# Adaptive-norm mixer stack: attention, Fourier, convolution, gated recurrence, gated attention

A Trainium2 kernel in Tile, and a series of changes to it. Each change is traced through the code, then its result is given.

The residual stream stays in SBUF as `xT`, eight blocks of 128 channels by 256 tokens, and passes through an attention and Fourier mixer, a gated FFN, a convolution module, a second FFN, a gated recurrence and a gated attention. `Weights` streams weight chunks by DMA into `raw` tiles, splits each half into a high and a low F32R part, and `project` multiplies both parts on PE into one-bank PSUM tiles that ACT and V evacuate. The norms use `Sums`, which adds squares on V and PE, and `spread`, which copies a per-token column to all 128 rows. Modulation vectors are computed in the gaps, on PE by `pump` or on V by `dve_tick`, in the order of `MV_ORDER`. PE, SP and Pool keep program order, and dependencies between tiles order the remaining work.

## The inputs

The reference program's inputs, by name, type and shape:

~~~text
x: float32 [1, 256, 1024]
c: float32 [1, 1024]
ctx: float32 [1, 256, 1024]
c_ctx: float32 [1024]
ada_w: float32 [2, 1024, 6144]
ada_b: float32 [2, 6144]
mix_norm_g: float32 [2, 1024]
ffn_norm_g: float32 [2, 1024]
ffn_w1: float32 [2, 1024, 2816]
ffn_w3: float32 [2, 1024, 2816]
ffn_w2: float32 [2, 2816, 1024]
ev_w_in: float32 [1, 1024, 2560]
ev_lambda_q1: float32 [1, 64]
ev_lambda_k1: float32 [1, 64]
ev_lambda_q2: float32 [1, 64]
ev_lambda_k2: float32 [1, 64]
ev_subln_g: float32 [1, 128]
ev_fourier_w: float32 [1, 4, 64, 64]
ev_w_out: float32 [1, 1024, 1024]
od_pw1_w: float32 [1, 1024, 2048]
od_pw1_b: float32 [1, 2048]
od_dw_w: float32 [1, 31, 1024]
od_dw_b: float32 [1, 1024]
od_ln_g: float32 [1, 1024]
od_ln_b: float32 [1, 1024]
od_pw2_w: float32 [1, 1024, 1024]
od_pw2_b: float32 [1, 1024]
final_g: float32 [1024]
c_2: float32 [1, 1024]
mod_w_2: float32 [2, 1024, 3072]
mod_b_2: float32 [2, 3072]
norm_g_2: float32 [2, 1024]
rg_w_in_2: float32 [1, 1024, 2048]
rg_conv_w_2: float32 [1, 4, 1024]
rg_conv_b_2: float32 [1, 1024]
rg_w_a_2: float32 [1, 4, 256, 256]
rg_b_a_2: float32 [1, 1024]
rg_w_x_2: float32 [1, 4, 256, 256]
rg_b_x_2: float32 [1, 1024]
rg_lambda_2: float32 [1, 1024]
rg_w_out_2: float32 [1, 1024, 1024]
kv_norm_g_2: float32 [1024]
kv_mod_w_2: float32 [1024, 2048]
kv_mod_b_2: float32 [2048]
w_kv_2: float32 [1024, 2048]
att_w_in_2: float32 [1, 1024, 2048]
att_w_out_2: float32 [1, 1024, 1024]
final_norm_g_2: float32 [1024]
~~~

## The kernel

This version passes the check below. Parts that the changes do not touch are left out, as marked.

~~~python
import math
from contextlib import ExitStack, contextmanager
import numpy as np
import concourse.bacc as bacc
import concourse.bass as bass
import concourse.tile as tile
from concourse import mybir
from concourse.bass_utils import run_bass_kernel_spmd
F32 = mybir.dt.float32
F32R = mybir.dt.float32r
AF = mybir.ActivationFunctionType
OP = mybir.AluOpType
AX = mybir.AxisListType
D = 1024
KT = 8
S = 256
FF = 2816
NF = FF // 256
EPS = 1e-6
HD = 6
TAPS = 31
HALO = TAPS // 2
NEG = -1e30
COLS = {}
# ... lines 25 to 36 left out
NCOLS = _layout()
def _constants():
# ... lines 39 to 55 left out
    quad = np.tile(np.eye(32, dtype=np.float32), (4, 1))
# ... lines 57 to 70 left out
    col = np.tile(np.arange(64, dtype=np.float32), S // 64)
    a32 = np.concatenate([row[:, None] * inv, col[:, None] * inv], axis=-1).astype(np.float32)
    cos = np.tile(np.cos(a32).T, (4, 1)).astype(np.float32)
    sin = np.tile(np.sin(a32).T, (4, 1)).astype(np.float32)
    one_col = np.zeros((128, 64), np.float32)
    one_col[:, 32] = 1.0
    cb = np.concatenate([perm, cos, sin, ct, st, cc, sc, one_col], axis=1)
    return np.ascontiguousarray(ca), np.ascontiguousarray(cb)
CB_OFF = {"perm": (0, 128), "cos": (128, 256), "sin": (384, 256), "ct": (640, 512), "st": (1152, 512),
          "cc": (1664, 128), "sc": (1792, 128), "one_col": (1920, 64)}
NCB = 1984
SEG = {n: i for i, n in enumerate((
    "a0.sh1", "a0.sc1", "a0.g1", "a0.sh2", "a0.sc2", "a0.g2", "a1.sh1", "a1.sc1", "a1.g1", "a1.sh2", "a1.sc2",
    "a1.g2", "m0.sh", "m0.sc", "m0.g", "m1.sh", "m1.sc", "m1.g", "kv.sh", "kv.sc"))}
MV_ORDER = [("dve", "a0.g1"), ("dve", "a0.sh2"), ("dve", "a0.sc2"),
            ("dve", "a0.g2"), ("dve", "a1.sh1"), ("dve", "a1.sc1"), ("dve", "a1.g1"), ("dve", "a1.sh2"),
            ("pe", "a1.sc2"), ("dve", "m0.sh"), ("pe", "a1.g2"), ("dve", "m0.sc"), ("dve", "kv.sh"),
            ("dve", "kv.sc"), ("dve", "m0.g"), ("pe", "m1.sh"), ("pe", "m1.sc"), ("pe", "m1.g")]
class Weights:
    RAW = 3
    def __init__(self, rawp, hlp, load, split):
        self.rawp, self.load_, self.split_ = rawp, load, split
        self.slots = [("h", hlp)] * 5
        self.chunks, self.raws, self.halves, self.held = [], {}, {}, []
        self.loaded = self.done = self.used = 0
    def add(self, kind, src):
        self.chunks.append((kind, src))
    def load(self, n=1):
        while n and self.loaded < min(len(self.chunks), self.done // 2 + self.RAW):
            raw = self.rawp.tile([128, 2048], F32, name="raw", tag="raw")
            self.load_(raw, self.chunks[self.loaded][1])
            self.raws[self.loaded] = raw
            self.loaded += 1
            n -= 1
    def ahead(self, n=9):
        while n and self.slots and self.done < 2 * self.loaded:
            c, j = divmod(self.done, 2)
            kind = self.chunks[c][0]
            raw = self.raws[c]
            a = 8 if kind != "rows" else 4
            if kind == "cols":
                v = raw.rearrange("p (k m) -> p k m", k=8)[:, :, 128 * j:128 * j + 128]
            else:
                v = raw[:, 1024 * j:1024 * j + 1024].rearrange("p (k m) -> p k m", k=a)
            slot = self.slots.pop(0)
            if slot[0] == "mvp":
                t = slot[1].tile([128, 2, 1024], F32R, name="mvp", tag="mvp")
                hi, lo = [t[:, i].rearrange("p (k m) -> p k m", k=a) for i in range(2)]
            else:
                hi, lo = [slot[1].tile([128, a, 1024 // a], F32R, name=slot[0] + t, tag=slot[0] + t)
                          for t in ("hi", "lo")]
            self.last = self.split_(v, hi, lo)
            self.halves[self.done] = (hi, lo, slot)
            self.done += 1
            n -= 1
            if j:
                del self.raws[c]
            self.load(self.RAW)
    def get(self, n=1):
        self.slots += self.held
        self.load(self.RAW)
        self.ahead()
        out = [self.halves.pop(self.used + i) for i in range(n)]
        self.held = [x[2] for x in out]
        self.used += n
        return [x[:2] for x in out]
def body(ctx, tc, A):
    nc = tc.nc
    V, ACT, G, SP, PE = nc.vector, nc.scalar, nc.gpsimd, nc.sync, nc.tensor
    ET = mybir.EngineType
    ctx.enter_context(tc.manual_schedule(engines={ET.PE, ET.SP, ET.Pool}))
    consts = ctx.enter_context(tc.tile_pool(name="consts", bufs=1))
    rawp = ctx.enter_context(tc.tile_pool(name="rawp", bufs=3))
    hlp = ctx.enter_context(tc.tile_pool(name="hlp", bufs=5))
    mvp = ctx.enter_context(tc.tile_pool(name="mvp", bufs=3))
    wk = ctx.enter_context(tc.tile_pool(name="wk", bufs=2))
    psm = ctx.enter_context(tc.tile_pool(name="psm", bufs=3, space=bass.MemoryType.PSUM))
    psa = ctx.enter_context(tc.tile_pool(name="psa", bufs=4, space=bass.MemoryType.PSUM))
    psv = ctx.enter_context(tc.tile_pool(name="psv", bufs=1, space=bass.MemoryType.PSUM))
    cols = consts.tile([128, NCOLS], F32, name="cols")
    SP.dma_start(cols, A["cols"])
    ca = consts.tile([128, 428], F32, name="ca")
    G.dma_start(ca, A["ca"])
    xT = consts.tile([128, KT, S], F32, name="xT")
    SP.dma_start(xT, A["xT"])
    def col(name, i=0, n=1):
        o = COLS[name][0] + i
        return cols[:, o:o + n]
    def cview(name):
        o, n = COLS[name]
        return cols[:, o:o + n]
# ... lines 162 to 167 left out
    eps = consts.tile([128, 1], F32, name="eps")
    V.memset(eps, EPS)
    onesd = consts.tile([128, 128], F32, name="onesd")
    V.memset(onesd, 1.0 / D)
    def mm_tile():
        return psm.tile([128, 512], F32, name="mm", tag="mm")
    def acc_tile():
        return psa.tile([128, 512], F32, name="acc", tag="acc")
    def tmp(name="t", w=256, pool=None, bufs=2):
        return (pool or wk).tile([128, w], F32, name=name, tag=f"{name}{w}", bufs=bufs)
    sc = consts.tile([128, 24], F32, name="sc")
    ACT.activation(sc, cols[:, 0:24], AF.Silu)
    st0 = consts.tile([128, KT, 32], F32, name="st0")
    V.tensor_copy(st0[:, :, 0:16], sc[:, 0:8, None].to_broadcast([128, 8, 16]))
    V.tensor_copy(st0[:, :, 16:32], sc[:, 8:16, None].to_broadcast([128, 8, 16]))
    mods = consts.tile([128, len(SEG), 8], F32, name="mods")
    modc = consts.tile([128, 2, 8], F32, name="modc")
# ... lines 185 to 195 left out
    def mv_load(n=9):
        while n and mv.free and mv.loaded < len(mv.chunks):
# ... lines 198 to 201 left out
            w = pool.tile([128, 2, 1024], F32, name=name, tag=name)
# ... lines 203 to 212 left out
    def mv_done():
        mv.free.append(mv.tiles.pop(mv.used)[1])
        mv.used += 1
        mv_load()
    def mv_finish(s, ps):
        row = wk.tile([128, 256], F32, name="mvrow", tag="mvrow", bufs=1)
# ... lines 219 to 228 left out
        mv.todo.insert(0, out)
    def tick():
        if mv.todo:
            mv.todo.pop(0)()
    def flush():
        while mv.todo:
            tick()
    def mod(name):
        if SEG[name] not in mv.ready:
            flush()
        assert SEG[name] in mv.ready, name
        return mods[:, SEG[name]]
    def pump(n, ready=False):
        for _ in range(n):
            w, s, q = mv_next("pe")
            if q == 0:
                if not ready:
                    flush()
                mv.ps = psv.tile([128, 256], F32, name="mvps", tag="mvps")
            o = 0 if s < 12 else 16
            for kk in range(2):
                k = 2 * q + kk
                st = sc[:, o + k:o + k + 1].to_broadcast([128, 32])
                for g in range(4):
                    PE.matmul(mv.ps[32 * g:32 * g + 32], st, w[:, kk, 256 * g:256 * g + 256],
                              start=(k == 0), stop=(k == KT - 1), skip_group_check=True, tile_position=(0, 32 * g))
            mv_done()
            if q == 3:
                ps = mv.ps
                mv.todo.append(lambda: mv_finish(s, ps))
    def dve_tick(n):
        mv.due += n
        while mv.due >= 2:
            mv.due -= 2
            if mv.used >= mv.stop or mv.chunks[mv.used][0] != "dve":
                mv.due = 0
                return
            w, s, q = mv_next("dve")
            kk = mv.op
            k = 2 * q + kk
            o = 0 if s < 12 else 16
            c = sc[:, o + k:o + k + 1]
            if k == 0:
                while mv.pending >= mv.room:
                    tick()
                mv.acc = mv.accp.tile([128, 1024], F32, name="vacc", tag="vacc", bufs=mv.room)
            with later():
                if k == 0:
                    V.tensor_scalar(mv.acc, w[:, kk], c, None, op0=OP.mult)
                else:
                    V.scalar_tensor_tensor(out=mv.acc, in0=w[:, kk], scalar=c, in1=mv.acc,
                                           op0=OP.mult, op1=OP.add)
            mv.op = (mv.op + 1) % 2
            if mv.op == 0:
                mv_done()
                if q == 3:
                    mv.pending += 1
                    def sums(acc=mv.acc, s=s):
                        mv.pending -= 1
                        ps = psv.tile([128, 256], F32, name="mvps", tag="mvps")
                        for g in range(4):
                            PE.matmul(ps[32 * g:32 * g + 32], ones[:, 0:32], acc[:, 256 * g:256 * g + 256],
                                      start=True, stop=True, skip_group_check=True, tile_position=(0, 32 * g))
                        mv_finish(s, ps)
                    mv.todo += [lambda: None] * mv.lag + [sums]
    crit = []
    @contextmanager
    def later():
        with ExitStack() as st:
            for i in crit:
                st.enter_context(tc.issue_after(i))
            yield
    def gain(name, scale, g):
        t = consts.tile([128, KT], F32, name=name)
        V.scalar_tensor_tensor(out=t, in0=scale, scalar=1.0, in1=g, op0=OP.add, op1=OP.mult)
        return t
    def load(raw, src):
        SP.dma_start(raw.rearrange("p (a b) -> p a b", a=src.shape[1]), src if len(src.shape) == 3 else
                     src.rearrange("p a b -> p (a b)"))
# ... lines 308 to 312 left out
    W = Weights(rawp, hlp, load, split)
# ... lines 314 to 356 left out
    def mm3(pss, whls, xhl, ks=range(KT), xs=None, bank=1, before=None):
        n = len(ks)
        for i, k in enumerate(ks):
            if before:
                before(k)
            for b, (ps, whl) in enumerate(zip(pss, whls)):
                mm3k(ps, whl, xhl, k, k, i == 0 and b % bank == 0, i == n - 1, xs)
    def hilo(hi, lo, t, bias=None):
        if bias is None:
            a = ACT.activation(hi, t, AF.Copy)
            b = V.tensor_tensor(out=lo, in0=t, in1=hi, op=OP.subtract)
        else:
            a = ACT.activation(hi, t, AF.Identity, bias=bias)
            b = V.scalar_tensor_tensor(out=lo, in0=t, scalar=bias, in1=hi, op0=OP.add, op1=OP.subtract)
        return [a.ins, b.ins]
    def project(nblocks, hl, evac, first=2, hook=None, ks=range(KT), before=None, n=0, accs=range(3)):
        while n < nblocks:
            m = first if n == 0 else 1
            ws = W.get(m)
            crit.clear()
            w = hl[0].shape[2]
            pss = [(acc_tile() if n + i in accs else mm_tile())[:, 0:w] for i in range(m)]
            mm3(pss, ws, hl, ks, before=before if n == 0 else None)
            for i in range(m):
                evac(n + i, pss[i])
                if hook:
                    hook(n + i)
            tick()
            n += m
    class Sums:
        def __init__(self, n=1, dve=0, weights=None, to=None):
            self.ps = None
            self.n, self.pend, self.count, self.at, self.dve, self.acc = n, [], 0, 0, dve, None
            self.w, self.to = weights, to
        def add(self, *ts):
            if self.count < self.dve:
                if self.acc is None:
                    self.acc = ts
                else:
                    to = self.acc if self.to is None else self.to
                    for o, a, t in zip(to, self.acc, ts):
                        V.tensor_tensor(out=o, in0=a, in1=t, op=OP.add)
                    self.acc = to
                if self.count == self.dve - 1:
                    self.pend.append(self.acc)
            else:
                self.pend.append(ts)
            self.count += 1
        def square(self, x):
            sq = tmp("sa", bufs=2) if self.count == 0 and self.dve else tmp("sq", bufs=4)
            ACT.activation(sq, x, AF.Square)
            self.add(sq)
        def pe(self):
            self.ps = self.ps or mm_tile()
            last = KT - max(self.dve - 1, 0) - 1
            for ts in self.pend:
                for i, t in enumerate(ts):
                    for j in range(2):
                        o = self.ps[:, 2 * i + j:2 * i + j + 1] if self.w is None else self.ps[:, j:j + 3:2]
                        r = onesd[:, 0:1] if self.w is None else self.w[:, self.at]
                        PE.matmul(o, t[:, 128 * j:128 * j + 128], r,
                                  start=(self.at == 0 and i + j == 0), stop=(self.at == last), skip_group_check=True)
                self.at += 1
            self.pend = []
    def spread(v, room=acc_tile):
        n = v.shape[1]
        dg = wk.tile([128, 4, 128], F32, name="dg", tag="dg", bufs=1)[:, 0:n]
        for j in range(n):
            V.tensor_scalar(dg[:, j], ident, v[:, j:j + 1], None, op0=OP.mult)
        ps = room()[:, 0:128 * n]
        PE.matmul(ps, ones, dg.rearrange("p a b -> p (a b)"), start=True, stop=True)
        return ps
    def small(n=2):
        return wk.tile([128, n], F32, name="sm", tag=f"sm{n}", bufs=4)
    dum = consts.tile([128, 1], F32, name="dum")
    def warm(n):
        ps = mm_tile()
        for _ in range(n):
            PE.matmul(ps[:, 0:128], onesd, onesd, start=True, stop=True)
    def preload(func):
        tc.keep_in_program_order(ACT.activation(dum, eps, func))
    def inverse(sums):
        r = small()
        ACT.activation(r, sums.ps[:, 0:2], AF.Sqrt, bias=eps)
        V.reciprocal(r, r)
        return r
    def rstd(sums, fillers=0):
        sums.pe()
        pump(fillers)
        return spread(inverse(sums))
    hn = []
    def htile():
        pool = hn[0]
        hn.reverse()
        hh = pool.tile([128, KT, S + 2], F32R, name="hhi", tag="hhi")
        hl = pool.tile([128, KT, S + 2], F32R, name="hlo", tag="hlo")
        return hh[:, :, 0:S], hl[:, :, 0:S], hh, hl
    def modulated(x, rb, gn, sh, hl, ks=range(KT)):
        hi, lo = hl[:2]
        for k in ks:
# ... lines 457 to 460 left out
    class Raw:
        def __init__(self, g, sh, hl=None):
            self.g, self.sh = g, sh
            self.hl = hl or htile()[2:]
# ... lines 465 to 468 left out
        def add(self, n):
            hi, lo = self.hl
            g = self.g[:, n:n + 1]
            a = ACT.activation(hi[:, n, 0:S], xT[:, n], AF.Identity, scale=g)
            b = V.scalar_tensor_tensor(out=lo[:, n, 0:S], in0=xT[:, n], scalar=g, in1=hi[:, n, 0:S],
                                       op0=OP.mult, op1=OP.subtract)
            crit[:] = [a.ins, b.ins]
        def products(self, sums, chain=inverse, rooms=(acc_tile, acc_tile, acc_tile, acc_tile), at=(3, 4)):
            ws = W.get(4)
            crit.clear()
            pss = [room()[:, 0:S + 2] for room in rooms]
            def before(k):
                if k == at[0]:
                    sums.pe()
                    self.r = chain(sums)
                if k == at[1]:
                    self.rb = spread(self.r, mm_tile)
                    self.rs = tmp("sa", bufs=2)
                    ACT.activation(self.rs, self.rb, AF.Copy)
            mm3(pss, ws, self.hl, before=before)
            return pss
        def normed(self):
            h = htile()
            crit[:] = modulated(xT, self.rb, self.g, self.sh, h)
            return h
        def settle(self, ps):
# ... lines 495 to 498 left out
            return t, b
    def residual(ps, n, gate):
        V.scalar_tensor_tensor(out=xT[:, n], in0=ps, scalar=gate[:, n:n + 1], in1=xT[:, n],
                               op0=OP.mult, op1=OP.add)
    def residual_project(hl, gate, raw=None, ks=range(KT), before=None):
        sums = Sums(1, KT)
        def evac(n, ps):
            residual(ps, n, gate)
            sums.square(xT[:, n])
            if raw:
                raw.add(n)
        preload(AF.Sqrt)
        project(KT, hl, evac, 4, None, ks, before, 0, range(4 if before else 3))
        return sums
    def ffn(fp, raw, pss, gate, cols2, hook, following):
# ... lines 514 to 546 left out
        for f in range(NF):
            gh = fp.tile([128, 2, 256], F32R, name="gh", tag="gh", bufs=2)
            gl = fp.tile([128, 2, 256], F32R, name="gl", tag="gl", bufs=2)
            def evac(j, ps):
                s = tmp("fs")
                ACT.activation(s, ps[:, 0:256], AF.Silu)
                g = tmp("fg")
                V.tensor_tensor(out=g, in0=s, in1=ps[:, 256:512], op=OP.mult)
                hilo(gh[:, j], gl[:, j], g)
# ... lines 556 to 585 left out
    with ExitStack() as p1:
        l0 = p1.enter_context(tc.tile_pool(name="l0", bufs=1, reuse_waits="tile"))
        ksb = l0.tile([128, HD * 512], F32, name="ksb", tag="ksb").rearrange("p (a b) -> p a b", a=HD)
        qz = l0.tile([128, HD * 512], F32, name="qz", tag="qz").rearrange("p (a c b) -> p a c b", a=HD, c=2)
        fsb = l0.tile([128, 2, 256], F32, name="fsb")
        fw = l0.tile([128, 2, 128], F32, name="fw")
        vsb = l0.tile([128, 3072], F32, name="vsb", tag="vsb").rearrange("p (a b) -> p a b", a=4)
        cb = l0.tile([128, KT * (S + 2)], F32, name="cb", tag="cb")
        def cbv(name):
            o, n = CB_OFF[name]
            return cb[:, o:o + n]
# ... lines 597 to 603 left out
        with ExitStack() as p0:
            cxp = p0.enter_context(tc.tile_pool(name="cxp", bufs=1, reuse_waits="tile"))
            hh = cxp.tile([128, KT, 512], F32R, name="h0hi")
            hl_ = cxp.tile([128, KT, 512], F32R, name="h0lo")
            raws = [rawp.tile([128, 2048], F32, name="raw", tag="raw") for _ in range(3)]
            W.held = [W.slots.pop(0) for _ in range(5)]
            whl = [[p.tile([128, KT, 128], F32R, name=n + t, tag=n + t) for t in ("hi", "lo")] for n, p in W.held]
# ... lines 611 to 613 left out
            def arrive(j):
                for i in range(2):
                    mvt[j, i] = mvp.tile([128, 2, 1024], F32, name="mvp", tag="mvp").rearrange(
# ... lines 617 to 622 left out
            def adaln(j, between=None):
                ps = psv.tile([128, 256], F32, name="mvps", tag="mvps")
# ... lines 625 to 631 left out
                mrow[j] = wk.tile([128, 256], F32, name="mvrow", tag="mvrow", bufs=1)
# ... lines 633 to 663 left out
            gx = consts.tile([128, KT], F32, name="gx")
            gc = consts.tile([128, KT], F32, name="gc")
# ... lines 666 to 689 left out
            def constants():
                ACT.activation(le, le, AF.Exp)
                lam = l0.tile([128, 1], F32, name="lam")
                V.scalar_tensor_tensor(out=lam, in0=le[:, 0:1], scalar=0.2, in1=le[:, 1:2], op0=OP.add, op1=OP.subtract)
                e = consts.tile([128, 8], F32, name="e")
                z = consts.tile([128, 8], F32, name="z")
                z2 = consts.tile([128, 8], F32, name="z2")
                pz = consts.tile([128, 8], F32, name="pz")
                sp4 = consts.tile([128, 8], F32, name="sp4")
# ... lines 699 to 712 left out
                hb = consts.tile([128, 2, 8], F32, name="hb")
# ... lines 714 to 717 left out
            def key(h, ps):
                kr = cT[:, h]
                ACT.activation(kr, ps[:, 256:512], AF.Copy)
                ACT.activation(ksb[:, h, 0:256], ps[:, 0:256], AF.Copy)
                pend.append((kr, [(0, 128, ksb[:, h, 256:512])]))
            pk = [acc_tile() for _ in range(4)] + [mm_tile()]
            activations(0)
            lp = l0.tile([128, 2], F32, name="lp")
# ... lines 726 to 728 left out
            le = l0.tile([128, 2], F32, name="le")
# ... lines 730 to 757 left out
            def ropes(n=2):
                while pend and n:
                    rope(*pend.pop(0))
                    n -= 1
            ps = mm_tile()
            mm3([ps], W.get(1), (hh, hl_))
            ropes()
            key(HD - 1, ps)
            dve_tick(3)
            for h in range(HD):
                ps = mm_tile()[:, 0:256]
                mm3([ps], W.get(1), (hh, hl_), xs=slice(256, 512))
                ropes()
                kr = cT[:, (HD + h) % KT]
                ACT.activation(kr, ps, AF.Copy)
                pend.append((kr, [(0, 64, qz[0:64, h, 0]), (64, 128, qz[64:128, h, 1])]))
                tick()
                dve_tick(3)
            def rows(ws, tb, hh, hl_):
                ps = mm_tile()[:, 0:256]
                ts = slice(128 * tb, 128 * tb + 128)
                for k in range(KT):
                    hi, lo = ws[k // 4]
# ... lines 781 to 784 left out
            for c in range(4):
                ws = W.get(2)
                for tb in (range(4) if c < 3 else range(2, 4)):
                    ps = rows(ws, tb, hh, hl_)
                    ropes()
                    if c < 3:
                        ACT.activation(vsb[:, tb, 256 * c:256 * c + 256], ps, AF.Copy)
                    else:
                        ACT.activation(fsb[:, tb - 2], ps, AF.Copy)
                    tick()
                    dve_tick(2)
            while mv.used < mv.stop:
                dve_tick(1)
            flush()
        with ExitStack() as p2:
            at = p2.enter_context(tc.tile_pool(name="at", bufs=2, reuse_waits="tile"))
            mv.accp, mv.room, mv.stop, mv.lag = at, 1, 12, 0
            osb = at.tile([128, HD, 256], F32, name="osb", tag="osb", bufs=1)
            pss = psv.tile([128, 256], F32, name="mvps", tag="mvps")[:, 0:2 * HD]
            rr = at.tile([128, 2 * HD], F32, name="rr", tag="rr", bufs=1)
            sg = at.tile([128, 1], F32, name="sg", tag="sg", bufs=1)
            V.tensor_scalar(sg, col("subln_g"), 0.8, None, op0=OP.mult)
            half = {}
            aTs = {}
            def scores(i):
                h, qb = divmod(i, 2)
                p = at.tile([128, 2, 512], F32, name="p", tag="p", bufs=3)
                s = at.tile([128, 8], F32, name="s", tag="s", bufs=4)
# ... lines 813 to 820 left out
            def combine(i):
                p, s = half[i]
                V.reciprocal(s[:, 6:8], s[:, 4:6])
                V.tensor_scalar(s[:, 7:8], s[:, 7:8], lam, None, op0=OP.mult)
                ACT.activation(p[:, 1], p[:, 1], AF.Copy, scale=s[:, 7:8])
                a = V.scalar_tensor_tensor(out=p[:, 0], in0=p[:, 0], scalar=s[:, 6:7], in1=p[:, 1],
                                           op0=OP.mult, op1=OP.subtract)
                crit[:] = [a.ins]
            def turn(i):
                h, qb = divmod(i, 2)
                p, _ = half.pop(i)
                if qb == 0:
                    aTs[h] = at.tile([128, 4, 256], F32, name="aT", tag="aT")
# ... lines 834 to 838 left out
            def values(h):
                aT = aTs.pop(h)
                po = mm_tile()[:, 0:256]
                for kb in range(4):
                    PE.matmul(po, vsb[:, kb, 128 * h:128 * h + 128], aT[:, kb], start=(kb == 0), stop=(kb == 3))
                ACT.activation(osb[:, h], po, AF.Copy)
                sqs[h] = tmp("sq", bufs=4)
                ACT.activation(sqs[h], osb[:, h], AF.Square)
            def squares(h):
                sq = sqs.pop(h)
                for qb in range(2):
                    PE.matmul(pss[:, 2 * h + qb:2 * h + qb + 1], sq[:, 128 * qb:128 * qb + 128], ones[:, 0:1],
                              start=True, stop=True, skip_group_check=True)
# ... lines 852 to 855 left out
            def subln(h):
                pb = spread(rr[:, 2 * h:2 * h + 4], mm_tile)
                for j in range(2):
                    t = tmp("ht")
                    V.scalar_tensor_tensor(out=t, in0=osb[:, h + j], scalar=sg, in1=pb[:, 256 * j:256 * j + 256],
                                           op0=OP.mult, op1=OP.mult)
                    hilo(oh[:, h + j], ol[:, h + j], t)
# ... lines 863 to 865 left out
            def times(cbk):
                cs = slice(128 * cbk, 128 * cbk + 128)
                pq = mm_tile()
                for ti in range(2):
                    PE.matmul(pq[:, 0:256], fsb[:, ti, cs], ct[:, ti], start=(ti == 0), stop=(ti == 1))
                for ti in range(2):
                    PE.matmul(pq[:, 256:512], fsb[:, ti, cs], stt[:, ti], start=(ti == 0), stop=(ti == 1))
                t = at.tile([128, 512], F32, name="pqs", tag="pqs", bufs=1)
                ACT.activation(t, pq, AF.Copy)
                pqs.append(t)
            def channels(cbk):
                pz = mm_tile()[:, 0:256]
                PE.matmul(pz, cbv("cc"), pqs[cbk][:, 0:256], start=True, stop=False)
                PE.matmul(pz, cbv("sc"), pqs[cbk][:, 256:512], start=False, stop=True)
                zs = tmp("fs")
                ACT.activation(zs, pz, AF.Copy)
                pzs.append(zs)
            def groups(cbk):
                pf = mm_tile()[:, 0:256]
                PE.matmul(pf, fw[:, cbk], pzs[cbk], start=True, stop=True)
                t = tmp("fg")
                ACT.activation(t, pf, AF.Copy)
                hilo(oh[:, HD + cbk], ol[:, HD + cbk], t)
            NH = 2 * HD
            for i in range(NH + 3):
                if i < NH:
                    scores(i)
                if i == 1:
                    times(0)
                if i == 3:
                    channels(0)
                if 1 <= i <= NH:
                    combine(i - 1)
                    dve_tick(2)
                if i == NH:
                    times(1)
                if i >= 3:
                    turn(i - 3)
                if 7 <= i < NH and i % 2 == 1:
                    squares((i - 7) // 2)
                if i == NH:
                    oh = l0.tile([128, HD * 512], F32R, name="oh", tag="ksb")[:, 0:KT * S]
                    ol = l0.tile([128, HD * 512], F32R, name="ol", tag="qz")[:, 0:KT * S]
                    oh, ol = [t.rearrange("p (k s) -> p k s", s=S) for t in (oh, ol)]
                if i == NH + 1:
                    squares(3)
                    inverses(0, 4)
                if i >= 5 and i % 2 == 1:
                    values((i - 5) // 2)
                if i == NH + 1:
# ... lines 916 to 919 left out
            values(HD - 1)
            squares(HD - 2)
            subln(2)
            rh = l0.tile([128, 3072], F32R, name="rh", tag="vsb")[:, 0:KT * (S + 2)]
            rl = l0.tile([128, KT * (S + 2)], F32R, name="rl", tag="cb")
            raw = Raw(gain("gf0", mod("a0.sc2"), cview("ffn_g0")), mod("a0.sh2"),
                      [t.rearrange("p (k s) -> p k s", k=KT) for t in (rh, rl)])
            def out_norm(k):
# ... lines 928 to 930 left out
                if k == 2:
                    subln(4)
            sums = residual_project((oh, ol), mod("a0.g1"), raw, (6, 7, 0, 1, 2, 3, 4, 5),
                                    out_norm)
            pss = raw.products(sums)
    hn += [ctx.enter_context(tc.tile_pool(name=f"hn{i}", bufs=1, reuse_waits="tile")) for i in range(2)]
    mvx = ctx.enter_context(tc.tile_pool(name="mvx", bufs=1, reuse_waits="tile"))
    mv.free.append(("mvx", mvx))
    W.slots.append(("x", mvx))
    mv_load()
    with tc.tile_pool(name="f0", bufs=1, reuse_waits="tile") as fp:
        mv.accp, mv.room, mv.stop = fp, 2, 32
        raw, sums = ffn(fp, raw, pss, "a0.g2", None, lambda n=2: dve_tick(n),
                        lambda: Raw(gain("g1", mod("a1.sc1"), cview("mix_g1")), mod("a1.sh1")))
    pss = raw.products(sums, inverse, (acc_tile, acc_tile, mm_tile, mm_tile), (5, 7))
    with ExitStack() as p3:
        cv = p3.enter_context(tc.tile_pool(name="cv", bufs=1, reuse_waits="tile"))
        mv.accp, mv.room, mv.stop = cv, 1, 40
        PADW = 288
        XW = S + 28
        up = cv.tile([128, 3, PADW], F32, name="up")
        G.memset(up, 0.0)
        vv = cv.tile([128, KT, S], F32, name="vv")
# ... lines 954 to 956 left out
        def glu(n, pa, pg):
            tg, bg = raw.settle(pg)
            V.tensor_tensor(out=bg, in0=bg, in1=pw1b[:, 8 + n:9 + n], op=OP.add)
            sg = tmp("fs")
            ACT.activation(sg, tg, AF.Sigmoid, bias=bg)
            ta, ba = raw.settle(pa)
            V.tensor_tensor(out=ba, in0=ba, in1=pw1b[:, n:n + 1], op=OP.add)
            V.scalar_tensor_tensor(out=up[:, n % 3, HALO:HALO + S], in0=ta, scalar=ba, in1=sg,
                                   op0=OP.add, op1=OP.mult)
            x4 = cv.tile([128, 4, XW], F32, name="x4", tag="x4", bufs=3)
            for t in range(4):
                SP.dma_start(x4[32 * t:32 * t + 32], up[:, n % 3, t:t + XW])
            x4s[n] = x4
        def taps(n):
            w4 = cv.tile([128, 4, 8, 32], F32, name="w4", tag="w4", bufs=2)
            with later():
                V.tensor_tensor(out=w4, in0=quad[:, None, None, :].to_broadcast([128, 4, 8, 32]),
                                in1=dww[:, n, :, :, None].to_broadcast([128, 4, 8, 32]), op=OP.mult)
            w4s[n] = w4
        macc = cv.tile([128, 256], F32, name="macc")
        s4 = cv.tile([128, 256], F32, name="s4")
        sq0 = cv.tile([128, 256], F32, name="sq0")
# ... lines 979 to 984 left out
        def conv(n):
            x4, w4 = x4s.pop(n), w4s.pop(n)
            pc = acc_tile()[:, 0:256]
            for r in range(8):
                for g in range(4):
                    PE.matmul(pc[32 * g:32 * g + 32], w4[:, g, r], x4[:, g, 4 * r:4 * r + S],
                              start=(r == 0), stop=(r == 7), skip_group_check=True, tile_position=(0, 32 * g))
            ACT.activation(vv[:, n], pc, AF.Identity, bias=col("dw_b", n))
            if n == 1:
                V.tensor_tensor(out=macc, in0=vv[:, 0], in1=vv[:, 1], op=OP.add)
            elif n in (2, 3):
                V.tensor_tensor(out=macc, in0=macc, in1=vv[:, n], op=OP.add)
            elif n > 3:
                center(n)
        def shift():
            pm = mm_tile()[:, 0:256]
            PE.matmul(pm, onesd, macc, start=True, stop=True)
            ACT.activation(s4, pm, AF.Copy, scale=2.0)
        for n in range(2):
            glu(n, *pss[2 * n:2 * n + 2])
        taps(0)
        tick()
        for n in range(2, KT):
            ws = W.get(2)
            pa, pg = acc_tile()[:, 0:S + 2], mm_tile()[:, 0:S + 2]
            mm3([pg], ws[1:2], raw.hl)
            mm3([pa], ws[0:1], raw.hl)
            crit.clear()
            glu(n, pa, pg)
            taps(n - 1)
            if n < 4:
                pump(2)
            tick()
            dve_tick(4)
            if n == 6:
                shift()
            conv(n - 2)
            if n == 6:
                for k in range(4):
                    center(k)
        gate = mod("a1.g1")
        gb = cv.tile([128, KT], F32, name="gb")
        V.tensor_tensor(out=gb, in0=gate, in1=cview("pw2_b"), op=OP.mult)
        flush()
        conv(KT - 2)
        taps(KT - 1)
        sums.pe()
        preload(AF.Sqrt)
        conv(KT - 1)
        pump(1)
        sums.pe()
        pump(1)
        mu = sums.ps[:, 0:2]
        rn = small(4)
# ... lines 1039 to 1042 left out
        V.tensor_tensor(out=var, in0=sums.ps[:, 2:4], in1=var, op=OP.subtract)
        ACT.activation(var, var, AF.Sqrt, bias=eps)
        V.reciprocal(rn[:, 0:2], var)
        V.scalar_tensor_tensor(out=rn[:, 2:4], in0=m2, scalar=-1.0, in1=rn[:, 0:2], op0=OP.mult, op1=OP.mult)
# ... lines 1047 to 1061 left out
    with tc.tile_pool(name="f1", bufs=1, reuse_waits="tile") as fp:
        mv.accp, mv.room, mv.stop = fp, 2, 60
        fg = cview("final_g")
        fg2 = consts.tile([128, KT, 2], F32, name="fg2")
# ... lines 1066 to 1075 left out
    def chain(sums):
        r = small()
        V.tensor_scalar(r, sums.ps[:, 0:2], EPS, EPS * EPS, op0=OP.mult, op1=OP.add)
        V.tensor_tensor(out=r, in0=r, in1=sums.ps[:, 2:4], op=OP.add)
        ACT.activation(r, r, AF.Sqrt)
        V.reciprocal(r, r)
        ACT.activation(r1c, sums.ps[:, 0:2], AF.Sqrt, bias=eps)
        V.reciprocal(r1c, r1c)
        return r
    pss = raw.products(sums, chain, (acc_tile, acc_tile, mm_tile, mm_tile), (5, 7))
    with ExitStack() as p4:
        rg = p4.enter_context(tc.tile_pool(name="rg", bufs=1, reuse_waits="tile"))
        ub = rg.tile([128, KT, S + 3], F32, name="ub")
        G.memset(ub[:, :, 0:3], 0.0)
        cu = rg.tile([128, KT, S], F32, name="cu")
        av = rg.tile([128, KT, S], F32, name="av")
        a2 = rg.tile([128, KT, S], F32, name="a2")
# ... lines 1093 to 1096 left out
        def evac_u(n, ps):
            t, b = raw.settle(ps)
            ACT.activation(ub[:, n, 3:3 + S], t, AF.Identity, bias=b)
            ACT.activation(cu[:, n], ub[:, n, 3:3 + S], AF.Identity, scale=cw[:, n, 3:4], bias=col("rg_conv_b", n))
            for t in range(3):
                V.scalar_tensor_tensor(out=cu[:, n], in0=ub[:, n, t:t + S], scalar=cw[:, n, t:t + 1],
# ... lines 1103 to 1106 left out
        for n in range(4, KT):
            project(n + 1, raw.hl, evac_u, 1, n=n, accs=(5, 7))
            if n in (4, 5, 6):
                pump(1)
        r1 = spread(r1c)
        wax = W.get(4)
        bv = cu
        crit[:] = last
        def gates(n):
            hd, j = divmod(n, 2)
            ps = acc_tile() if j else mm_tile()
            mm3([ps[:, 0:256]], [wax[j]], (uh, ul), (2 * hd, 2 * hd + 1))
            mm3([ps[:, 256:512]], [wax[2 + j]], (uh, ul), (2 * hd, 2 * hd + 1))
            th = tmp("fs")
            ACT.activation(th, ps[:, 0:256], AF.Tanh, bias=hb[:, 0, n:n + 1], scale=0.5)
            th2 = tmp("fg")
            ACT.activation(th2, ps[:, 256:512], AF.Tanh, bias=hb[:, 1, n:n + 1], scale=0.5)
            V.tensor_scalar(av[:, n], th, 1.0, sp4[:, n:n + 1], op0=OP.add, op1=OP.mult)
            V.scalar_tensor_tensor(out=bv[:, n], in0=th2, scalar=1.0, in1=cu[:, n], op0=OP.add, op1=OP.mult)
        def decay(n0, n1):
            for t, f, c in ((a2, AF.Exp, -2.0), (tv, AF.Tanh, 1.0), (av, AF.Exp, -1.0)):
                ACT.activation(t[:, n0:n1], av[:, n0:n1], f, scale=c)
            for n in range(n0, n1, 2):
                V.scalar_tensor_tensor(out=tv[:, n:n + 2], in0=a2[:, n:n + 2], scalar=1.0, in1=tv[:, n:n + 2],
                                       op0=OP.add, op1=OP.mult)
        for n in range(KT):
            gates(n)
            if n in (1,):
                pump(1)
            if n in (3, 5, 7):
                decay({3: 0, 5: 4, 7: 6}[n], n + 1)
        for n in range(KT):
            with later():
                V.scalar_tensor_tensor(out=xT[:, n], in0=xT[:, n], scalar=fg[:, n:n + 1], in1=r1,
                                       op0=OP.mult, op1=OP.mult)
        ACT.activation(tv, tv, AF.Sqrt, scale=0.25)
        hn.reverse()
        yh, yl, _, _ = htile()
        def evac_g(n, ps):
            V.tensor_tensor(out=bv[:, n], in0=tv[:, n], in1=bv[:, n], op=OP.mult)
            hs = tmp("fs")
            V.tensor_tensor_scan(hs, av[:, n], bv[:, n], 0.0, OP.mult, OP.add)
            sg = tmp("fg")
            t, b = raw.settle(ps)
            ACT.activation(sg, t, AF.Silu, bias=b)
            V.tensor_tensor(out=hs, in0=hs, in1=sg, op=OP.mult)
            hilo(yh[:, n], yl[:, n], hs)
        for n in range(KT):
            project(n + 1, raw.hl, evac_g, 1, n=n, accs=(0, 1, 2, 4, 6))
            if n in (1, 3, 5, 7):
                pump(1)
        raw2 = Raw(gain("gk", mod("kv.sc"), cview("kv_norm_g")), mod("kv.sh"))
        flush()
        mv.todo += [lambda: pump(1, True)] * 4
        sums = residual_project((yh, yl), mod("m0.g"), raw2)
        raw = raw2
    ga = gain("ga", mod("m1.sc"), cview("norm_g21"))
    sha = mod("m1.sh")
    pss = raw.products(sums)
    hk = raw.normed()
    with ExitStack() as p5:
        ab = p5.enter_context(tc.tile_pool(name="ab", bufs=2, reuse_waits="tile"))
        ha = htile()
        assert mv.used == len(mv.chunks)
        kk, vb, qq = [p.tile([128, 2, 1024], F32, name=n, tag=n) for n, p in (("mvp", mvp), ("mvp", mvp), ("mvx", mvx))]
        kk, qq = [t.rearrange("p a (k s) -> p (a k) s", s=S) for t in (kk, qq)]
# ... lines 1173 to 1178 left out
        oh = ab.tile([128, KT, S], F32R, name="oh", bufs=1)
        ol = ab.tile([128, KT, S], F32R, name="ol", bufs=1)
        sm = 128.0 ** -0.5
        probs, pTs, sgs = {}, {}, {}
        def scores2(h):
            s = ab.tile([128, 8], F32, name="s2", tag="s2", bufs=6)
            ps = []
            for qb in range(2):
# ... lines 1187 to 1189 left out
                p = ab.tile([128, 256], F32, name="p2", tag="p2", bufs=8)[:, 0:w]
# ... lines 1191 to 1204 left out
        def turn2(h):
# ... lines 1206 to 1211 left out
            pT = ab.tile([128, 2, 256], F32, name="pT", tag="pT")
            ACT.activation(pT[:, 0], pt[:, 0:256], AF.Copy)
            ACT.activation(pT[:, 1, 128:256], pt[:, 384:512], AF.Copy)
            pTs[h] = pT
        def values2(h):
            pT = pTs.pop(h)
            po = mm_tile()[:, 0:256]
            hs_ = slice(128 * h, 128 * h + 128)
            PE.matmul(po, vb[:, 0, hs_], pT[:, 0], start=True, stop=False, skip_group_check=True)
            PE.matmul(po[:, 128:256], vb[:, 1, hs_], pT[:, 1, 128:256], start=False, stop=True, skip_group_check=True)
            t = tmp("ht")
            V.tensor_tensor(out=t, in0=sgs.pop(h), in1=po, op=OP.mult)
            hilo(oh[:, h], ol[:, h], t)
        def gate2(h):
            ps = mm_tile()[:, 0:256]
            mm3([ps], W.get(1), ha)
            th, sg = tmp("fs"), tmp("fg")
            ACT.activation(th, ps, AF.Tanh, scale=0.5)
            V.scalar_tensor_tensor(out=sg, in0=th, scalar=1.0, in1=ps, op0=OP.add, op1=OP.mult)
            sgs[h] = sg
# ... lines 1232 to 1234 left out
        for c in range(4):
# ... lines 1236 to 1250 left out
                scores2(2 * c + 3)
            values2(2 * c + 1)
        flush()
        sums = residual_project((oh, ol), mod("m1.g"))
        rb = rstd(sums)
        for k in range(KT):
            V.scalar_tensor_tensor(out=xT[:, k], in0=xT[:, k], scalar=col("final_norm_g_2", k), in1=rb,
                                   op0=OP.mult, op1=OP.mult)
            if k in (3, 5, 7):
                k0 = {3: 0, 5: 4, 7: 6}[k]
                SP.dma_start(A["out"][k0:k + 1].rearrange("k p s -> p k s"), xT[:, k0:k + 1])
def _chunks(w):
    k, n = w.shape
    return w.reshape(8, 128, n // 256, 256).transpose(2, 1, 0, 3)
def _col(v):
    return np.asarray(v).reshape(-1, 128).T
def _layout_inputs(i):
    f = {k: np.asarray(v) for k, v in i.items()}
    a = {}
    a["xT"] = f["x"][0].T.reshape(KT, 128, S).transpose(1, 0, 2)
    a["cT"] = f["ctx"][0].T.reshape(KT, 128, S).transpose(1, 0, 2)
    ada_w, ada_b = f["ada_w"], f["ada_b"]
# ... lines 1273 to 1318 left out
def kernel(**inputs):
    arrays = _layout_inputs(inputs)
    nc = bacc.Bacc("TRN2", target_bir_lowering=False, num_devices=1)
    A = {k: nc.dram_tensor(f"{k}_d", v.shape, mybir.dt.from_np(v.dtype), kind="ExternalInput").ap()
         for k, v in arrays.items()}
    A["out"] = nc.dram_tensor("out_d", (KT, 128, S), F32, kind="ExternalOutput").ap()
# ... lines 1325 to 1330 left out
~~~

## The check

Each version is built for the chip and then run in the instruction-level simulator with its race detector on. The run must end, and the outputs must be finite and agree with the reference within bounds. A version can fail by a data race (a PSUM bank conflict among them), a semaphore race, a deadlock, NaN or inf, wrong values, a read of memory that it has not written, or a refusal by the build. The simulator fills memory that was never written with NaN and refuses most reads of bytes that still belong to an earlier tile. Tile gives a tile its slot at its first write; tiles of one tag take their slots in the order in which the code first writes them, while other ready work may be reordered; a deadlock over slots is found when the kernel is built.

## Change 1, to the kernel above

~~~diff
--- before.py
+++ after.py
@@ -420,11 +420,10 @@
             self.pend = []
     def spread(v, room=acc_tile):
         n = v.shape[1]
-        dg = wk.tile([128, 4, 128], F32, name="dg", tag="dg", bufs=1)[:, 0:n]
+        ps = room()[:, 0:128 * n]
         for j in range(n):
-            V.tensor_scalar(dg[:, j], ident, v[:, j:j + 1], None, op0=OP.mult)
-        ps = room()[:, 0:128 * n]
-        PE.matmul(ps, ones, dg.rearrange("p a b -> p (a b)"), start=True, stop=True)
+            PE.matmul(ps[:, 128 * j:128 * j + 128], v[:, j:j + 1].to_broadcast([128, 128]), ident,
+                      start=True, stop=True, skip_group_check=True)
         return ps
     def small(n=2):
         return wk.tile([128, n], F32, name="sm", tag=f"sm{n}", bufs=4)
~~~

Inside `spread`, the diagonal tile `dg` and its single matmul with `ones` give way to one matmul per column, with a broadcast column of `v` as stationary operand and `ident` as moving operand. Two things are to be checked: whether every row of `ps` receives the transposed column `v[:, j]`, and whether earlier slices of `ps` keep their data when a later matmul with `start=True` writes the same bank.

`v[:, j:j + 1].to_broadcast([128, 128])` is the stationary operand, so its element at contraction row k and output column p is v[k, j] for every p. The moving operand `ident` is 1 where k equals m and 0 elsewhere. Row p, column m of the slice is therefore the sum over k of v[k, j]·ident[k, m], which is v[m, j] for all 128 rows p. The removed `ones` times `dg` formed the same sum. `pump` already feeds PE a broadcast column as stationary operand.

`room()` returns a `[128, 512]` F32 tile, 2048 bytes per partition and so one bank. The removed `dg` had room for four slices, so n is at most 4, as in `spread(rr[:, 2 * h:2 * h + 4], mm_tile)`, whose slices are four disjoint runs of 128 columns. By the Trainium skill's page "PSUM — Partial Sum Buffer", a first matmul clears the written-bits of the whole bank but not its data. Each slice is written once, with `start=True` and `stop=True`, and nothing accumulates onto it later. A cleared bit thus changes no value, and every slice reaches its reader intact.

Verdict: it passes the check.

Result: the version passed the check.

## Change 2, on top of change 1

This one passes the check and is taken as given; a later change starts from it.

~~~diff
--- before.py
+++ after.py
@@ -406,10 +406,10 @@
             sq = tmp("sa", bufs=2) if self.count == 0 and self.dve else tmp("sq", bufs=4)
             ACT.activation(sq, x, AF.Square)
             self.add(sq)
-        def pe(self):
+        def pe(self, n=KT):
             self.ps = self.ps or mm_tile()
             last = KT - max(self.dve - 1, 0) - 1
-            for ts in self.pend:
+            for ts in self.pend[:n]:
                 for i, t in enumerate(ts):
                     for j in range(2):
                         o = self.ps[:, 2 * i + j:2 * i + j + 1] if self.w is None else self.ps[:, j:j + 3:2]
@@ -417,7 +417,7 @@
                         PE.matmul(o, t[:, 128 * j:128 * j + 128], r,
                                   start=(self.at == 0 and i + j == 0), stop=(self.at == last), skip_group_check=True)
                 self.at += 1
-            self.pend = []
+            self.pend = self.pend[n:]
     def spread(v, room=acc_tile):
         n = v.shape[1]
         ps = room()[:, 0:128 * n]
~~~

## Change 3, on top of change 2

~~~diff
--- before.py
+++ after.py
@@ -84,7 +84,7 @@
     "a1.g2", "m0.sh", "m0.sc", "m0.g", "m1.sh", "m1.sc", "m1.g", "kv.sh", "kv.sc"))}
 MV_ORDER = [("dve", "a0.g1"), ("dve", "a0.sh2"), ("dve", "a0.sc2"),
             ("dve", "a0.g2"), ("dve", "a1.sh1"), ("dve", "a1.sc1"), ("dve", "a1.g1"), ("dve", "a1.sh2"),
-            ("pe", "a1.sc2"), ("dve", "m0.sh"), ("pe", "a1.g2"), ("dve", "m0.sc"), ("dve", "kv.sh"),
+            ("pe", "a1.sc2"), ("pe", "a1.g2"), ("dve", "m0.sh"), ("dve", "m0.sc"), ("dve", "kv.sh"),
             ("dve", "kv.sc"), ("dve", "m0.g"), ("pe", "m1.sh"), ("pe", "m1.sc"), ("pe", "m1.g")]
 class Weights:
     RAW = 3
@@ -93,10 +93,11 @@
         self.slots = [("h", hlp)] * 5
         self.chunks, self.raws, self.halves, self.held = [], {}, {}, []
         self.loaded = self.done = self.used = 0
+        self.wait = False
     def add(self, kind, src):
         self.chunks.append((kind, src))
     def load(self, n=1):
-        while n and self.loaded < min(len(self.chunks), self.done // 2 + self.RAW):
+        while n and not self.wait and self.loaded < min(len(self.chunks), self.done // 2 + self.RAW):
             raw = self.rawp.tile([128, 2048], F32, name="raw", tag="raw")
             self.load_(raw, self.chunks[self.loaded][1])
             self.raws[self.loaded] = raw
@@ -127,7 +128,7 @@
                 del self.raws[c]
             self.load(self.RAW)
     def get(self, n=1):
-        self.slots += self.held
+        self.slots += [x for x in self.held if x[0] != "once"]
         self.load(self.RAW)
         self.ahead()
         out = [self.halves.pop(self.used + i) for i in range(n)]
@@ -477,6 +478,8 @@
             crit.clear()
             pss = [room()[:, 0:S + 2] for room in rooms]
             def before(k):
+                if sums.w is not None and k in (2, 3, 4):
+                    sums.pe(2)
                 if k == at[0]:
                     sums.pe()
                     self.r = chain(sums)
@@ -764,7 +767,7 @@
             key(HD - 1, ps)
             dve_tick(3)
             for h in range(HD):
-                ps = mm_tile()[:, 0:256]
+                ps = acc_tile()[:, 0:256]
                 mm3([ps], W.get(1), (hh, hl_), xs=slice(256, 512))
                 ropes()
                 kr = cT[:, (HD + h) % KT]
@@ -794,7 +797,8 @@
                     dve_tick(2)
             while mv.used < mv.stop:
                 dve_tick(1)
-            flush()
+            while mv.pending:
+                tick()
         with ExitStack() as p2:
             at = p2.enter_context(tc.tile_pool(name="at", bufs=2, reuse_waits="tile"))
             mv.accp, mv.room, mv.stop, mv.lag = at, 1, 12, 0
@@ -892,6 +896,7 @@
                 if i == 1:
                     times(0)
                 if i == 3:
+                    flush()
                     channels(0)
                 if 1 <= i <= NH:
                     combine(i - 1)
@@ -919,6 +924,8 @@
             values(HD - 1)
             squares(HD - 2)
             subln(2)
+            W.slots.insert(0, ("once", at))
+            W.ahead()
             rh = l0.tile([128, 3072], F32R, name="rh", tag="vsb")[:, 0:KT * (S + 2)]
             rl = l0.tile([128, KT * (S + 2)], F32R, name="rl", tag="cb")
             raw = Raw(gain("gf0", mod("a0.sc2"), cview("ffn_g0")), mod("a0.sh2"),
@@ -942,6 +949,7 @@
         raw, sums = ffn(fp, raw, pss, "a0.g2", None, lambda n=2: dve_tick(n),
                         lambda: Raw(gain("g1", mod("a1.sc1"), cview("mix_g1")), mod("a1.sh1")))
     pss = raw.products(sums, inverse, (acc_tile, acc_tile, mm_tile, mm_tile), (5, 7))
+    pump(2)
     with ExitStack() as p3:
         cv = p3.enter_context(tc.tile_pool(name="cv", bufs=1, reuse_waits="tile"))
         mv.accp, mv.room, mv.stop = cv, 1, 40
@@ -1004,15 +1012,18 @@
         taps(0)
         tick()
         for n in range(2, KT):
+            W.wait = n == KT - 1
             ws = W.get(2)
             pa, pg = acc_tile()[:, 0:S + 2], mm_tile()[:, 0:S + 2]
             mm3([pg], ws[1:2], raw.hl)
             mm3([pa], ws[0:1], raw.hl)
             crit.clear()
             glu(n, pa, pg)
+            W.wait = False
+            W.load(W.RAW)
             taps(n - 1)
-            if n < 4:
-                pump(2)
+            if n in {2: 2}:
+                pump({2: 2}[n])
             tick()
             dve_tick(4)
             if n == 6:
@@ -1027,10 +1038,9 @@
         flush()
         conv(KT - 2)
         taps(KT - 1)
-        sums.pe()
+        pump(1)
         preload(AF.Sqrt)
         conv(KT - 1)
-        pump(1)
         sums.pe()
         pump(1)
         mu = sums.ps[:, 0:2]
@@ -1107,7 +1117,8 @@
             project(n + 1, raw.hl, evac_u, 1, n=n, accs=(5, 7))
             if n in (4, 5, 6):
                 pump(1)
-        r1 = spread(r1c)
+        r1 = rg.tile([128, S], F32, name="r1")
+        ACT.activation(r1, spread(r1c), AF.Copy)
         wax = W.get(4)
         bv = cu
         crit[:] = last
@@ -1134,10 +1145,6 @@
                 pump(1)
             if n in (3, 5, 7):
                 decay({3: 0, 5: 4, 7: 6}[n], n + 1)
-        for n in range(KT):
-            with later():
-                V.scalar_tensor_tensor(out=xT[:, n], in0=xT[:, n], scalar=fg[:, n:n + 1], in1=r1,
-                                       op0=OP.mult, op1=OP.mult)
         ACT.activation(tv, tv, AF.Sqrt, scale=0.25)
         hn.reverse()
         yh, yl, _, _ = htile()
~~~

The change reorders `MV_ORDER` and its pumps, adds `W.wait` and a `once` weight slot, moves several flushes and sums, copies `r1` to SBUF, and removes the loop scaling `xT`. Two things are to be checked: whether `xT` carries the `fg` and `r1` factors when `residual_project` with `m0.g` updates it, and whether `pump` and `dve_tick` meet every chunk under its listed engine.

In the version it starts from, the deleted loop replaced each of the eight blocks `xT[:, n]` by `xT[:, n]` times `fg[:, n:n + 1]` times `r1`. The added lines still produce `r1`, now copied into a `[128, S]` tile of `rg`, but none of them writes `xT`. `residual` computes `ps` times gate plus `xT[:, n]`. So `residual_project((yh, yl), mod("m0.g"), raw2)` adds the gated product to x, where the stream has to be x·fg·r1.

The last norm cannot restore this. `rstd(sums)` gives one factor per token for the whole sum, while `r1` belongs to the x term alone and `fg` differs by channel.

The engine order holds. `q` runs from 0 to 3, so `a1.sc2` and `a1.g2` are chunks 32 to 39, both "pe", and `dve_tick` returns at such a chunk. The two `pump(2)` calls take 32 to 35. The number of pumps in the convolution part does not change, so the later ones that took `a1.g2` before still take it, now as 36 to 39. `mv.stop` of 60 then admits `m0.sh` and the rest up to chunk 59 on V. Chunks are right, and the stream reaching the output is not.

Verdict: it gives wrong values.

Result: the version gave wrong values.

~~~text
output 0 (1, 256, 1024): relative error 3.718e-01 (under 2e-2 is asked for); farthest at (0, 7, 1006): 8.455928802490234 for -11.928479194641113
~~~

## Change 4, on top of change 1

~~~diff
--- before.py
+++ after.py
@@ -1107,7 +1107,8 @@
             project(n + 1, raw.hl, evac_u, 1, n=n, accs=(5, 7))
             if n in (4, 5, 6):
                 pump(1)
-        r1 = spread(r1c)
+        r1 = rg.tile([128, S], F32, name="r1")
+        ACT.activation(r1, spread(r1c), AF.Copy)
         wax = W.get(4)
         bv = cu
         crit[:] = last
@@ -1134,10 +1135,6 @@
                 pump(1)
             if n in (3, 5, 7):
                 decay({3: 0, 5: 4, 7: 6}[n], n + 1)
-        for n in range(KT):
-            with later():
-                V.scalar_tensor_tensor(out=xT[:, n], in0=xT[:, n], scalar=fg[:, n:n + 1], in1=r1,
-                                       op0=OP.mult, op1=OP.mult)
         ACT.activation(tv, tv, AF.Sqrt, scale=0.25)
         hn.reverse()
         yh, yl, _, _ = htile()
@@ -1156,6 +1153,9 @@
                 pump(1)
         raw2 = Raw(gain("gk", mod("kv.sc"), cview("kv_norm_g")), mod("kv.sh"))
         flush()
+        for n in range(KT):
+            V.scalar_tensor_tensor(out=xT[:, n], in0=xT[:, n], scalar=fg[:, n:n + 1], in1=r1,
+                                   op0=OP.mult, op1=OP.mult)
         mv.todo += [lambda: pump(1, True)] * 4
         sums = residual_project((yh, yl), mod("m0.g"), raw2)
         raw = raw2
@@ -1250,14 +1250,19 @@
                 scores2(2 * c + 3)
             values2(2 * c + 1)
         flush()
-        sums = residual_project((oh, ol), mod("m1.g"))
+        gate = mod("m1.g")
+        sums = Sums(1, KT - 1)
+        def evac(n, ps):
+            residual(ps, n, gate)
+            sums.square(xT[:, n])
+            ACT.activation(xT[:, n], xT[:, n], AF.Copy, scale=col("final_norm_g_2", n))
+        preload(AF.Sqrt)
+        project(KT, (oh, ol), evac, 4)
         rb = rstd(sums)
-        for k in range(KT):
-            V.scalar_tensor_tensor(out=xT[:, k], in0=xT[:, k], scalar=col("final_norm_g_2", k), in1=rb,
-                                   op0=OP.mult, op1=OP.mult)
-            if k in (3, 5, 7):
-                k0 = {3: 0, 5: 4, 7: 6}[k]
-                SP.dma_start(A["out"][k0:k + 1].rearrange("k p s -> p k s"), xT[:, k0:k + 1])
+        for k0, k1 in ((0, 2), (2, 4), (4, 6), (6, 8)):
+            V.tensor_tensor(out=xT[:, k0:k1], in0=xT[:, k0:k1], in1=rb[:, None].to_broadcast([128, k1 - k0, S]),
+                            op=OP.mult)
+            SP.dma_start(A["out"][k0:k1].rearrange("k p s -> p k s"), xT[:, k0:k1])
 def _chunks(w):
     k, n = w.shape
     return w.reshape(8, 128, n // 256, 256).transpose(2, 1, 0, 3)
~~~

`r1` is copied into SBUF, the scaling of `xT` by `fg` and `r1` moves to just before the `m0.g` projection, and the final norm's gain moves into the last projection's `evac`. Two things are to be checked: whether nothing between the old and new places needs the scaled `xT`, and whether `sums.square` reads each `xT[:, n]` before the in-place Copy applies `final_norm_g_2`.

Between the old and new places stand the Sqrt of `tv`, `htile`, the `evac_g` projections with their pumps, the construction of `raw2` and `flush()`. The pumps and `flush()` serve the modulation vectors. The projections multiply `raw.hl`, filled earlier from the unscaled `xT`. `evac_g` works on `tv`, `bv`, `av` and `raw.settle(ps)`, which also serves `evac_u`, before either place. `Raw.add` of `raw2` reads `xT[:, n]` only inside `residual_project`, after `residual`, so after the new loop. `r1c` has two columns, so `r1` is 256 wide, equal to S, and its tile in `rg` lives until `p4` ends. The stream is scaled once, before `residual` reads it.

In the last `evac`, V writes `xT[:, n]`, then ACT runs Square on it, then ACT runs the in-place Copy with `final_norm_g_2`. Both ACT instructions share one queue, strict FIFO, and the Copy's write depends on the Square's read. Only block n is touched, so no later residual sees a gained block. `Sums(1, KT - 1)` has `last` = 8 − 6 − 1 = 1, matching its two entries, the sum of seven squares and the eighth. The final product with `rb` is x·g·rb.

Verdict: it passes the check.

Result: the version passed the check.

## Change 5, on top of change 4

~~~diff
--- before.py
+++ after.py
@@ -1131,7 +1131,7 @@
                                        op0=OP.add, op1=OP.mult)
         for n in range(KT):
             gates(n)
-            if n in (1,):
+            if n in (3,):
                 pump(1)
             if n in (3, 5, 7):
                 decay({3: 0, 5: 4, 7: 6}[n], n + 1)
~~~

The single `pump(1)` in the loop over `gates` runs after the fourth call of `gates` instead of after the second. Two things are to be checked: whether the four pumps of `m1.sh` still finish before the pump that opens `m1.sc` takes the one `mvps` slot, and whether the later release of the weight tile leaves the loads queued by `mv_load` able to proceed.

The `evac_u` loop pumps at n = 4, 5 and 6, which are q = 0, 1 and 2 of `m1.sh`, all into the `mv.ps` taken at q = 0. The moved call is q = 3, and it appends `mv_finish` to `mv.todo`. `project` calls `tick()` after each `evac_g` block, so the block n = 0 already starts that entry. The next pump comes after block n = 1. It is q = 0 of `m1.sc`, and since `ready` is False it calls `flush()` before `psv.tile`. The one `mvps` slot therefore has its reader traced before its next owner.

The move crosses `gates(2)` and `gates(3)` only; `decay(0, 4)` still follows the pump. `gates` holds matmuls, ACT and V work, without a `W.get`, and uses `acc` and `mm` banks, never `psv`. Its weights `wax` come from the `W.get(4)` ahead of the loop. `mv_done()` runs after the pump's eight matmuls and calls `mv_load()` there, so release and refill move together. The refill waits for matmuls traced before it, which wait for nothing behind it, so the loads proceed.

Verdict: it passes the check.

Result: the version passed the check.

## Change 6, on top of change 4

~~~diff
--- before.py
+++ after.py
@@ -420,10 +420,11 @@
             self.pend = []
     def spread(v, room=acc_tile):
         n = v.shape[1]
+        dg = wk.tile([128, 4, 128], F32, name="dg", tag="dg", bufs=1)[:, 0:n]
+        for j in range(n):
+            V.tensor_scalar(dg[:, j], ident, v[:, j:j + 1], None, op0=OP.mult)
         ps = room()[:, 0:128 * n]
-        for j in range(n):
-            PE.matmul(ps[:, 128 * j:128 * j + 128], v[:, j:j + 1].to_broadcast([128, 128]), ident,
-                      start=True, stop=True, skip_group_check=True)
+        PE.matmul(ps, ones, dg.rearrange("p a b -> p (a b)"), start=True, stop=True)
         return ps
     def small(n=2):
         return wk.tile([128, n], F32, name="sm", tag=f"sm{n}", bufs=4)
@@ -1107,8 +1108,7 @@
             project(n + 1, raw.hl, evac_u, 1, n=n, accs=(5, 7))
             if n in (4, 5, 6):
                 pump(1)
-        r1 = rg.tile([128, S], F32, name="r1")
-        ACT.activation(r1, spread(r1c), AF.Copy)
+        r1 = spread(r1c)
         wax = W.get(4)
         bv = cu
         crit[:] = last
@@ -1135,6 +1135,10 @@
                 pump(1)
             if n in (3, 5, 7):
                 decay({3: 0, 5: 4, 7: 6}[n], n + 1)
+        for n in range(KT):
+            with later():
+                V.scalar_tensor_tensor(out=xT[:, n], in0=xT[:, n], scalar=fg[:, n:n + 1], in1=r1,
+                                       op0=OP.mult, op1=OP.mult)
         ACT.activation(tv, tv, AF.Sqrt, scale=0.25)
         hn.reverse()
         yh, yl, _, _ = htile()
@@ -1222,7 +1226,7 @@
             V.tensor_tensor(out=t, in0=sgs.pop(h), in1=po, op=OP.mult)
             hilo(oh[:, h], ol[:, h], t)
         def gate2(h):
-            ps = mm_tile()[:, 0:256]
+            ps = acc_tile()[:, 0:256]
             mm3([ps], W.get(1), ha)
             th, sg = tmp("fs"), tmp("fg")
             ACT.activation(th, ps, AF.Tanh, scale=0.5)
~~~

The change restores the `dg` form of `spread`, leaves `r1` in PSUM, adds a loop scaling `xT` after the `gates` loop, and moves the result of `gate2` to `acc_tile`. Two things are to be checked: whether `xT` is multiplied by `fg` and `r1` exactly once before the `m0.g` projection, and whether `acc` slots come free in time for `gate2` and the holders of `r1`.

The diff adds a loop after `gates` that writes `xT[:, n]` times `fg[:, n:n + 1]` times `r1` for the eight n. The version it starts from already has the same statement after `flush()`, just ahead of `residual_project((yh, yl), mod("m0.g"), raw2)`, and the diff leaves it standing. Both loops work in place on the same blocks with the same `r1`, so sixteen scalings run where eight belong.

The first loop leaves x·fg·r1, and the second turns it into x·fg²·r1². `residual` then adds gate times `ps`, and `ps` carries no such extra factor. The ratio of the two terms is off by fg·r1, per channel and per token. The final `rb` is one factor per token on the whole sum, so it cannot take this out.

The slots hold as far as the printed lines show. `r1` takes one of four `acc` slots, its last reader stands before `residual_project`, and `gate2` runs later in `p5`. There each `gate2` tile is read by one Tanh and one V instruction and is then free. The fault is in the residual stream.

Verdict: it gives wrong values.

Result: the version gave wrong values.

~~~text
output 0 (1, 256, 1024): relative error 3.017e-01 (under 2e-2 is asked for); farthest at (0, 2, 911): 12.182960510253906 for -9.189773559570312
~~~

## Change 7, on top of change 4

~~~diff
--- before.py
+++ after.py
@@ -420,10 +420,11 @@
             self.pend = []
     def spread(v, room=acc_tile):
         n = v.shape[1]
+        dg = wk.tile([128, 4, 128], F32, name="dg", tag="dg", bufs=1)[:, 0:n]
+        for j in range(n):
+            V.tensor_scalar(dg[:, j], ident, v[:, j:j + 1], None, op0=OP.mult)
         ps = room()[:, 0:128 * n]
-        for j in range(n):
-            PE.matmul(ps[:, 128 * j:128 * j + 128], v[:, j:j + 1].to_broadcast([128, 128]), ident,
-                      start=True, stop=True, skip_group_check=True)
+        PE.matmul(ps, ones, dg.rearrange("p a b -> p (a b)"), start=True, stop=True)
         return ps
     def small(n=2):
         return wk.tile([128, n], F32, name="sm", tag=f"sm{n}", bufs=4)
@@ -1107,8 +1108,7 @@
             project(n + 1, raw.hl, evac_u, 1, n=n, accs=(5, 7))
             if n in (4, 5, 6):
                 pump(1)
-        r1 = rg.tile([128, S], F32, name="r1")
-        ACT.activation(r1, spread(r1c), AF.Copy)
+        r1 = spread(r1c)
         wax = W.get(4)
         bv = cu
         crit[:] = last
@@ -1135,6 +1135,10 @@
                 pump(1)
             if n in (3, 5, 7):
                 decay({3: 0, 5: 4, 7: 6}[n], n + 1)
+        for n in range(KT):
+            with later():
+                V.scalar_tensor_tensor(out=xT[:, n], in0=xT[:, n], scalar=fg[:, n:n + 1], in1=r1,
+                                       op0=OP.mult, op1=OP.mult)
         ACT.activation(tv, tv, AF.Sqrt, scale=0.25)
         hn.reverse()
         yh, yl, _, _ = htile()
@@ -1153,9 +1157,6 @@
                 pump(1)
         raw2 = Raw(gain("gk", mod("kv.sc"), cview("kv_norm_g")), mod("kv.sh"))
         flush()
-        for n in range(KT):
-            V.scalar_tensor_tensor(out=xT[:, n], in0=xT[:, n], scalar=fg[:, n:n + 1], in1=r1,
-                                   op0=OP.mult, op1=OP.mult)
         mv.todo += [lambda: pump(1, True)] * 4
         sums = residual_project((yh, yl), mod("m0.g"), raw2)
         raw = raw2
~~~

The change restores the `dg` form of `spread`, leaves `r1` in PSUM, and moves the loop scaling `xT` from before the `m0.g` projection back to after the `gates` loop. Two things are to be checked: whether `xT` is multiplied by `fg` and `r1` exactly once before that projection, and whether `gates` can obtain its `acc` slots while `r1` occupies one.

The diff adds eight in-place scalings of `xT[:, n]` by `fg[:, n:n + 1]` and `r1` after the `gates` loop and deletes the eight ahead of `residual_project`, so the count stays one per block. The projections between the two places read `raw.hl`, filled before from the unscaled `xT`, and `residual` reads `xT[:, n]` after the scaling has written it. `later()` queues the scalings behind the instructions in `crit`, all traced earlier, so those edges form no circle. `spread` again builds `dg[k, m]` as ident[k, m]·v[k, j], and `ones` sums over k to v[m, j] in every row. For `r1c` that is two slices, 256 columns, in one bank.

`r1` takes one of the four `acc` slots. `gates` asks for one at n = 1, 3, 5 and 7 and for `mm` at even n. Each `acc` tile is read by two Tanh activations that do not need `r1`, so the other three slots suffice for all four requests. The scalings need only `xT`, `fg`, `r1` and the earlier `crit` instructions, so `r1` is released as well.

Verdict: it passes the check.

Result: the version passed the check.
